# A change to a kernel

A Trainium2 kernel in raw Bass. Each change is traced through the code before it is run; then its result is given, and at the end why.

## The inputs

From the reference program:

~~~python
D_MODEL = 1024
BATCH = 1
SEQ = 1024
DEPTH = 1
DEC_BATCH = 1
DEC_SEQ = 256
PAST_LEN = 128
D_MIX = D_MODEL
HY_WIDTH = D_MIX // 2
HY_STREAMS = 3
SHORT_CONV = 3
FILT_BANDS = 16
FILT_EMB = 1 + 2 * FILT_BANDS
FILT_HIDDEN = 64
DECAY_TARGET = 1e-2
FAST_DECAY_PCT = 0.3
SLOW_DECAY_PCT = 1.5
N_HEADS = 8
QK_NOPE = 64
QK_ROPE = 32
QK_DIM = QK_NOPE + QK_ROPE
V_DIM = 64
MLA_WIDTH = N_HEADS * V_DIM
Q_LORA = 256
KV_LORA = 128
ROPE_THETA = 10000.0
Q_BLOCK = 128
D_FF = 4 * D_MODEL
PLE_DIM = 256
EPS = 1e-6
IN_COLS = HY_STREAMS * HY_WIDTH + Q_LORA + KV_LORA + QK_ROPE
kernel_name = "hymba_hyena_mla_encoder"
F32 = jnp.float32
~~~

The reference program's inputs, by name, type and shape:

~~~text
x_prompt: float32 [1, 1024, 1024]
x_sample: float32 [1, 256, 1024]
p_prompt: float32 [1, 1, 1024, 256]
p_sample: float32 [1, 1, 256, 256]
attn_norm_w: float32 [1, 1024]
w_in: float32 [1, 1024, 1952]
conv_w: float32 [1, 3, 1536]
conv_b: float32 [1, 1536]
filt_w1: float32 [1, 33, 64]
filt_b1: float32 [1, 64]
filt_freq: float32 [1, 64]
filt_w2: float32 [1, 64, 64]
filt_b2: float32 [1, 64]
filt_w3: float32 [1, 64, 1024]
filt_bias: float32 [1, 512]
q_a_norm_w: float32 [1, 256]
w_q_b: float32 [1, 256, 768]
kv_a_norm_w: float32 [1, 128]
w_kv_b: float32 [1, 128, 1024]
q_norm_w: float32 [1, 96]
k_norm_w: float32 [1, 96]
hy_out_norm_w: float32 [1, 512]
mla_out_norm_w: float32 [1, 512]
w_out: float32 [1, 1024, 1024]
mlp_norm_w: float32 [1, 1024]
w_mlp1: float32 [1, 1024, 4096]
w_mlp2: float32 [1, 4096, 1024]
w_ple_gate: float32 [1, 1024, 1024]
w_ple_proj: float32 [1, 256, 1024]
ple_norm_w: float32 [1, 1024]
~~~

## The kernel

This version passes the check below. Parts that the changes do not touch are left out, as marked.

~~~python
import math
from contextlib import ExitStack
import numpy as np
import concourse.bass as bass
from concourse import mybir
F32 = mybir.dt.float32
F32R = mybir.dt.float32r
ALU = mybir.AluOpType
ACT = mybir.ActivationFunctionType
AX = mybir.AxisListType
P = 128
D = 1024
LP, LS = 1024, 256
T = LP + LS
KD = D // P
HW = 512
CT = HW // P
NH, ROPE, QK = 8, 32, 96
EPS = 1e-6
BANK = 512
TOKENS = [(0, 512), (512, 512), (1024, 256)]
TZ = T + 1
SEG = [(0, 0, LP), (LP + 1, LP, LS)]
B_IN = 0
B_ATT = B_IN + 16
B_OUT = B_ATT + 9
# ... lines 27 to 29 left out
B_END = B_GATE + 8
J_IN = 0
# ... lines 32 to 38 stand in the diff
ADDED = [[1, 2] + [2 * m + 1 for m in range(2, 8)], [3, 4] + [2 * m + 2 for m in range(2, 8)]]
J_MLP = J_D + 21
# ... lines 41 to 56 left out
class Steps:
    def __init__(self, eng, sem):
        self.eng, self.sem, self.start, self.count = eng, sem, 0, 0
    def did(self, ins):
        ins.then_inc(self.sem, 1)
        self.count += 1
    def settle(self, but=0):
        self.eng.wait_ge(self.sem, self.start + self.count - but)
    def link(self, ins):
        self.did(ins)
        self.settle()
    def enter(self, i, per):
        self.before, self.per = self.start + self.count, per
        self.start, self.count = i * per + self.before, 0
    def leave(self, times):
        assert self.count == self.per, (self.count, self.per)
        self.start, self.count = self.before + times * self.per, 0
def build(nc, A, OUT):
    with ExitStack() as ctx:
        def sem(name):
            return ctx.enter_context(nc.semaphore(name))
        SLAB = 212448
        ctx.enter_context(nc.sbuf_tensor("slab", [P, SLAB // 4], F32))
        BASE = 16512
        def at(name, cols, offset, dt=F32, parts=P):
            assert offset % 32 == 0 and offset + 4 * cols <= SLAB - 32, (name, offset + 4 * cols)
            return nc.alloc_sbuf_tensor_at(name, [parts, cols], dt, offset=BASE + offset)
        TB, GB = 4 * T, 4 * BANK
        PRM, LSUM, NMAX, CON, RING = 0, 384, 704, 736, 1760
        R1 = RING + 6 * 4096
        R2 = R1 + 16 * TB
        ZB = -(-CT * 4 * TZ // 32) * 32
        R3 = R2 + 2 * ZB
        R4 = R3 + 4 * TB
        prm = at("prm", NPARAM, PRM)
# ... lines 92 to 97 stand in the diff
        ones, ident = con[:, 0:P], con[:, P:2 * P]
        wst = [at(f"wst{s}", 1024, RING + 4096 * s) for s in range(2)]
        wh = [at(f"wh{s}", 1024, RING + 4096 * (2 + s), F32R) for s in range(2)]
        wl = [at(f"wl{s}", 1024, RING + 4096 * (4 + s), F32R) for s in range(2)]
# ... lines 102 to 106 left out
        def par(name, k=0):
            return prm[:, PCOL[name] + k:PCOL[name] + k + 1]
# ... lines 109 to 127 left out
        zc = at("zc", CT * TZ, R2 + ZB)
# ... lines 129 to 145 left out
        om = x0c
        kroped, krsq, tabq = [at(n, T, R3 + k * TB) for k, n in enumerate(["kroped", "krsq", "tabq"])]
        con2 = at("con2", 560, R3 + 3 * TB)
        selq = con2[:, 0:1]
        selk = [con2[:, 8 * k:8 * k + 8] for k in range(1, 6)]
        spread = [con2[0:NH, 48 + P * k:48 + P * (k + 1)] for k in range(4)]
# ... lines 152 to 157 stand in the diff
        ql = [at(f"ql{s}", T, R1 + (8 + s) * TB, F32R) for s in range(2)]
        kh = [at(f"kh{s}", T, R1 + (10 + s) * TB, F32R) for s in range(2)]
        kl = [at(f"kl{s}", T, R1 + (12 + s) * TB, F32R) for s in range(2)]
        vs = at("vs", 10 * 256, R1 + 14 * TB, F32R)
        ex = [at(f"ex{s}", LP, R4 + 4096 * s) for s in range(2)]
        pth = [at(f"pth{s}", 8 * 256, R4 + 8192 + 8192 * s, F32R) for s in range(2)]
        ptl = [at(f"ptl{s}", 8 * 256, R4 + 24576 + 8192 * s, F32R) for s in range(2)]
        csq0, csq1, cf0, cf1, cf2, cf3 = [at(n, T, R4 + 8192 + k * TB) for k, n in
                                          enumerate(["csq0", "csq1", "cf0", "cf1", "cf2", "cf3"])]
        csq, cf, ksq = [csq0, csq1], [cf0, cf1, cf2, cf3], [csq0, csq1, cf0, cf1]
# ... lines 168 to 173 stand in the diff
        xhl = at("xhl", 8 * T, R2, F32R)
        xh = [tok(xhl, k) for k in range(4)] + [tok(XH, k) for k in range(4)]
# ... lines 176 to 182 left out
        ps = ctx.enter_context(nc.psum_tensor("ps", [P, 8 * BANK], F32))
        def acc(j):
            s = j % 2 * 3 * BANK
            return ps[:, s:s + T]
        def bank(k, n=BANK):
            return ps[:, k * BANK:k * BANK + n]
        def sub(t, k):
            return t[:, k * P:(k + 1) * P]
        prm_in, filt_in, decay_in = sem("prm_in"), sem("filt_in"), sem("decay_in")
        w_in0, w_in1 = sem("w_in0"), sem("w_in1")
        w_loaded = [w_in0, w_in1]
        w_hi, w_lo = sem("w_hi"), sem("w_lo")
        mm_done, acc_free = sem("mm_done"), sem("acc_free")
        dve_step = sem("dve_step")
        filt_mm, filt_arg, filt_sin, y_ready = sem("filt_mm"), sem("filt_arg"), sem("filt_sin"), sem("y_ready")
        kern_ev = sem("kern_ev")
        y_hi, y_lo, spec_mm, spec_free = sem("y_hi"), sem("y_lo"), sem("spec_mm"), sem("spec_free")
        table_in = [sem(f"table_in{k}") for k in range(4)]
        table_hi, table_lo = sem("table_hi"), sem("table_lo")
        kst_out0, kst_out1, kf_in0, kf_in1 = sem("kst_out0"), sem("kst_out1"), sem("kf_in0"), sem("kf_in1")
        kst_out, kf_in = [kst_out0, kst_out1], [kf_in0, kf_in1]
        x_in = [sem(f"x_in{k}") for k in range(KD)]
        x_sq, x_sum, x_hi, x_lo = sem("x_sq"), sem("x_sum"), sem("x_hi"), sem("x_lo")
        z_ready, zt_mm, zt_ev, hy_done = sem("z_ready"), sem("zt_mm"), sem("zt_ev"), sem("hy_done")
# ... lines 207 to 213 stand in the diff
        s_mm, s_max, s_exp, t_mm, t_hi, t_lo, pv_mm, o_cp, o_ev = [
            sem(n) for n in ("s_mm", "s_max", "s_exp", "t_mm", "t_hi", "t_lo", "pv_mm", "o_cp", "o_ev")]
        linv_ready, pst_in = sem("linv_ready"), sem("pst_in")
        xr_in = [sem(f"xr_in{k}") for k in range(KD)]
        ss_ready = sem("ss_ready")
        n_sq, n_sum, n_rt, n_hi, n_lo = [sem(n) for n in ("n_sq", "n_sum", "n_rt", "n_hi", "n_lo")]
# ... lines 220 to 230 stand in the diff
                sp.dma_start(wst[slot][:, :], A["wb"][bass.ds(b, 1)].rearrange("a p c -> p (a c)")
                             ).then_inc(w_loaded[slot], 16)
# ... lines 233 to 238 stand in the diff
                sp.dma_start(stage[g % 4], A["tab"][g][:, 0:BANK]).then_inc(table_in[g % 4], 16)
            sp.dma_start(feat[:, :], A["feat"]).then_inc(filt_in, 16)
# ... lines 241 to 265 left out
            sp.wait_ge(w_lo, 16)
            for n, (g, inverse) in enumerate(TABLES):
# ... lines 268 to 271 left out
                if not inverse:
                    if g >= 2:
# ... lines 274 to 289 stand in the diff
                sp.dma_start(tok(X, k), tok(A["xT"], k)).then_inc(xr_in[k], 16)
            with sp.Fori(0, 35) as i:
# ... lines 292 to 306 left out
        def _(act):
            fn = nc.scalar.activation
            def split(b, free=None, landed=None):
                act.wait_ge(w_loaded[b % 2], 16 * (b // 2 + 1) if landed is None else landed)
                if free is not None:
                    act.wait_ge(*free)
                fn(wh[b % 2][:, :], wst[b % 2][:, :], ACT.Copy).then_inc(w_hi, 1)
            def split_in(i, per, b, free):
                split(b, free, i * (8 * per) + 16 * (b // 2 + 1))
            def roots(job, n, done, cols=10, col=0, slot=None):
# ... lines 317 to 322 stand in the diff
            for layer in range(2):
                act.wait_ge(filt_arg, layer + 1)
                fn(fhid[:, :], farg[:, :], ACT.Sin).then_inc(filt_sin, 1)
            def spectrum_out(g):
# ... lines 327 to 329 left out
                fn(kst[g % 2][:, :], ps[:, g % 2 * 1024:g % 2 * 1024 + 1024], ACT.Copy).then_inc(spec_free, 1)
# ... lines 331 to 399 left out
            for g in range(8, 12):
                if g < GROUPS:
                    p_part(g, g % 2)
# ... lines 403 to 410 stand in the diff
            def key_squares(pair):
                act.wait_ge(mm_done, J_K + pair + 1)
# ... lines 413 to 419 stand in the diff
            fn(kroped[96:128, :], kroped[64:96, :], ACT.Copy).then_inc(kr_u, 1)
            act.wait_ge(mm_done, J_K + 5)
# ... lines 422 to 477 stand in the diff
                for c, o, n in SEG:
                    q = k % CT * TZ + c
                    ins = fn(XH[:, k * T + o:k * T + o + n], src[:, q:q + n], ACT.Identity, scale=w)
                ins.then_inc(n_hi, 1)
            def mixer_square(k, dst):
                for c, o, n in SEG:
                    q = k % CT * TZ + c
                    ins = fn(dst[:, o:o + n], (zc if k < CT else om)[:, q:q + n], ACT.Square)
                ins.then_inc(n_sq, 1)
# ... lines 487 to 498 stand in the diff
            side_root(0, HW)
            for k in range(CT):
                act.wait_ge(acc_free, SPREAD[k] + 1)
# ... lines 502 to 579 left out
            for m in range(KD):
# ... lines 581 to 589 left out
                fn(dsq[:, :], acc(j), ACT.Sigmoid).then_inc(acc_free, 1)
# ... lines 591 to 593 left out
        def _(pool):
            G = nc.gpsimd
            def lo_part(k, src, n):
                th, tl = tables[k]
                pool.wait_ge(table_hi, n)
                G.tensor_tensor(tl, src, th.bitcast(F32), ALU.subtract).then_inc(table_lo, 1)
            for g in range(GROUPS):
                lo_part(g % 4, stage[g % 4], g + 1)
# ... lines 602 to 607 stand in the diff
            st = Steps(dve, dve_step)
# ... lines 609 to 614 stand in the diff
                st.link(V.reciprocal(rinv[:, col:col + 10], root[:, col:col + 10]))
# ... lines 616 to 618 left out
            def tell(s):
                st.settle()
                dve.sem_inc(s, 1)
            def tt(o, a, b, op):
                st.did(V.tensor_tensor(o, a, b, op))
            def axpy(o, c, a, b, op=ALU.add):
                st.did(V.scalar_tensor_tensor(o, a, c, b, ALU.mult, op))
            def scale(o, a, c):
                st.did(V.tensor_scalar(o, a, c, None, ALU.mult))
# ... lines 628 to 634 left out
            for layer in range(2):
                bias, freq = par("filt_b1" if layer == 0 else "filt_b2"), par("filt_freq")
# ... lines 637 to 864 left out
            for g in range(8, GROUPS):
                product(g, g % 2, 80)
                dve.wait_ge(p_lo, g - 1)
# ... lines 868 to 874 stand in the diff
            I_ = lambda r: w[5 + 2 * (r - 1)]
            yt = zT[:, :].rearrange("p (c t) -> p c t", c=CT)
# ... lines 877 to 963 left out
            def gated(k):
                for c, o, n in SEG:
                    q = slice(k * TZ + c, k * TZ + c + n)
                    axpy(zc[:, q], par("filt_bias", k), zc[:, q], yt[:, k, o:o + n])
                st.settle()
# ... lines 969 to 976 stand in the diff
            def keys(pair):
# ... lines 978 to 986 left out
            V.tensor_tensor(krsq[:, :], tok(lat, 3), tok(lat, 3), ALU.mult).then_inc(kr_t, 1)
            dve.wait_ge(tab_in, 32)
            V.scalar_tensor_tensor(crot[:, :], tok(lat, 3), par("kr_norm"), ctab[:, :], ALU.mult, ALU.mult
# ... lines 990 to 996 stand in the diff
            dve.wait_ge(kr_u, 1)
            V.tensor_tensor(kroped[64:96, :], crot[64:96, :], cshift[64:96, :], ALU.add).then_inc(kr_s, 1)
            dve.wait_ge(kr_u, 2)
            dve.wait_ge(k_rt, 1)
# ... lines 1001 to 1082 stand in the diff
                src, w = (zc, par("hy_norm", k)) if k < CT else (om, par("mla_norm", k - CT))
                dve.wait_ge(n_hi, k + 1)
                for c, o, n in SEG:
                    q = k % CT * TZ + c
                    ins = V.scalar_tensor_tensor(XL[:, k * T + o:k * T + o + n], src[:, q:q + n], w,
# ... lines 1088 to 1249 left out
        def _(pe):
            mm = nc.tensor.matmul
            def passes(out, terms, first=True, last=True):
                n = len(terms)
                for k, ((ah, al), (bh, bl)) in enumerate(terms):
                    mm(out, ah, bh, start=first and k == 0, stop=False)
                    mm(out, ah, bl, start=False, stop=False)
                    ins = mm(out, al, bh, start=False, stop=last and k == n - 1)
                return ins
            def weights_ready(b):
                pe.wait_ge(w_lo, b + 1)
            def slot_ready(j):
                if not (isinstance(j, int) and j < 2):
                    pe.wait_ge(acc_free, j - 1)
            def linear(j, jslot, slot, subs, xs, waits=(), first=True, last=True, aside={}):
                if first:
                    slot_ready(j)
                for k, (s, (xh, xl)) in enumerate(zip(subs, xs)):
                    if waits:
                        pe.wait_ge(*waits[k])
                    for a, b in ((wh, xh), (wh, xl), (wl, xh)):
                        for o, n in TOKENS:
                            ins = mm(acc(jslot)[:, o:o + n], sub(a[slot], s), b[:, o:o + n],
                                     start=(first and k == 0 and a is wh and b is xh),
                                     stop=(last and k == len(subs) - 1 and a is wl))
                    if last and k == len(subs) - 1:
                        ins.then_inc(mm_done, 1)
                    for step in aside.get(k, ()):
                        step()
            def sums(j, jslot, squares, col=0, vec=None):
                for t in range(10):
                    ins = mm(acc(jslot)[:, col + t:col + t + 1], sub(squares, t), ones[:, 0:1] if vec is None else vec,
                             start=True, stop=True)
                return ins
# ... lines 1284 to 1379 left out
            lx = [(tok(LH, k), tok(LL, k)) for k in range(3)]
# ... lines 1381 to 1387 left out
            for o, n in TOKENS:
                for k, t in enumerate(ksq + [krsq]):
                    ins = mm(acc(J_K + 4)[0:NH, o:o + n], selk[k], t[:, o:o + n], start=(k == 0), stop=(k == 4))
# ... lines 1391 to 1470 stand in the diff
                ins = nc.tensor.transpose(acc(J_D)[0:NH, t * P:(t + 1) * P], lsum[:, t * NH:(t + 1) * NH], ident)
            ins.then_inc(mm_done, 1)
# ... lines 1473 to 1621 left out
    wb = np.zeros((B_END, 8, P, P), np.float32)
# ... lines 1623 to 1625 left out
    cols = [w_in[:, a:b] for a, b in order] + [np.concatenate([both, both], 1)]
    for c in range(CT):
        for part in (1, 2, 0):
# ... lines 1629 to 1636 left out
        wb[B_ATT, p] = kv[:, :, 0:64].reshape(P, P)
# ... lines 1638 to 1672 left out
def kernel(**inputs):
# ... lines 1674 to 1678 left out
    tabq, tabk = rotary_tables()
# ... lines 1680 to 1689 left out
    }
# ... lines 1691 to 1696 stand in the diff
    y = run_bass_kernel_spmd(nc, [arrays], core_ids=[0]).results[0]["yT"]
    y = np.asarray(y).reshape(P, KD, T).transpose(2, 1, 0).reshape(T, D)
    return np.ascontiguousarray(y[:LP])[None], np.ascontiguousarray(y[LP:])[None]
~~~

## The check

Each version is built for the chip and then run in the instruction-level simulator with its race detector on. The run must end, and the outputs must be finite and agree with the reference within bounds. A version can fail by a data race, a semaphore race, a deadlock, NaN or inf, wrong values, a read of memory that it has not written, or a refusal by the build. The simulator fills memory that was never written with NaN and refuses most reads of bytes that still belong to an earlier tile.

## Change 1, to the kernel above

~~~diff
--- before.py
+++ after.py
@@ -32,7 +32,7 @@
 J_LAT = J_IN + 18
 J_K = J_LAT + 3
 J_ATT = J_K + 5
-J_D = J_ATT + 24
+J_D = J_ATT
 SPREAD = [J_D + 2 + k for k in range(4)]
 W_OUT = [[J_D + 1, J_D + 6] + [J_D + 5 + 2 * m for m in range(2, 8)],
          [J_D + 7, J_D + 8] + [J_D + 6 + 2 * m for m in range(2, 8)]]
@@ -92,6 +92,8 @@
         lsum = at("lsum", 10 * NH, LSUM)
         nmax = at("nmax", 2, NMAX)
         con = at("con", 2 * P, CON)
+        qms = at("qms", 20, R4 + 8 * TB + 224)
+        mhalf = at("mhalf", 10, R4 + 8 * TB + 320)
         root = at("root", 20, R4 + 8 * TB)
         rinv = at("rinv", 20, R4 + 8 * TB + 96)
         gmax = at("gmax", 2, R4 + 8 * TB + 192)
@@ -152,6 +154,8 @@
         headsel = at("headsel", 2 * P, R3 + 3 * TB + 2304, parts=NH)
         oc = at("oc", 256, R3 + 3 * TB + 3328, parts=64)
         kinv = kroped[0:NH, :]
+        qsq = krsq
+        cfc = [wst[s][:, BANK:2 * BANK] for s in range(2)]
         LH = at("LH", 3 * T, R1, F32R)
         LL = at("LL", 3 * T, R1 + 3 * TB, F32R)
         qh = [at(f"qh{s}", T, R1 + (6 + s) * TB, F32R) for s in range(2)]
@@ -168,6 +172,8 @@
         crot, cshift = cf2, cf3
         ctab = at("ctab", T, R1 + 6 * TB)
         ctab2 = at("ctab2", T, R1 + 7 * TB)
+        vs0 = at("vs0", 10 * 256, R2 + ZB, F32R)
+        vs_ = [vs0, vs]
         linv = at("linv", T, R1 + 15 * TB, parts=NH)
         dsq, dss, drc, dt = [at(n, T, R3 + k * TB) for k, n in enumerate(["dsq", "dss", "drc", "dt"])]
         X = at("X", KD * T, R4)
@@ -207,7 +213,11 @@
         p_ready, p_hi, p_lo, inv_mm, inv_ev = [sem(n) for n in ("p_ready", "p_hi", "p_lo", "inv_mm", "inv_ev")]
         tab_in, con2_in, lat_n, lat_hi, lat_lo = [sem(n) for n in ("tab_in", "con2_in", "lat_n", "lat_hi", "lat_lo")]
         kr_t, kr_u, kr_s = sem("kr_t"), sem("kr_u"), sem("kr_s")
-        c_sq, c_rt, c_f, c_hi, c_lo, v_hi = [sem(n) for n in ("c_sq", "c_rt", "c_f", "c_hi", "c_lo", "v_hi")]
+        pq_mm, c_sq, c_f, c_hi, c_lo = [sem(n) for n in ("pq_mm", "c_sq", "c_f", "c_hi", "c_lo")]
+        qs_mm, qs_ev, rinv_ready, half_ready = [sem(n) for n in ("qs_mm", "qs_ev", "rinv_ready", "half_ready")]
+        ks_mm, v_mm, v_hi, v_lo = [sem(n) for n in ("ks_mm", "v_mm", "v_hi", "v_lo")]
+        hz_ready, hz_out = sem("hz_ready"), sem("hz_out")
+        hz_in = [sem(f"hz_in{k}") for k in range(CT)]
         k_sq, k_rt, kinv_ready, headsel_ready = [sem(n) for n in ("k_sq", "k_rt", "kinv_ready", "headsel_ready")]
         diag_ready, mix_add = sem("diag_ready"), sem("mix_add")
         side_mm, side_free, res_ready = sem("side_mm"), sem("side_free"), sem("res_ready")
@@ -220,11 +230,14 @@
         h_v, h_hi, h_lo = sem("h_v"), sem("h_hi"), sem("h_lo")
         pp_sq, sig_used, y_done, y_out = sem("pp_sq"), sem("sig_used"), sem("y_done"), sem("y_out")
         block = ctx.enter_context(nc.Block())
-        QT = [(h, t) for h in range(2) for t in range(10)]
-        NHALF = [2 if t < 8 else 1 for _, t in QT]
-        FIRST = [sum(NHALF[:s]) for s in range(21)]
-        def halves(s):
-            return [(FIRST[s] + e, 4 * e, 4) for e in range(2)] if QT[s][1] < 8 else [(FIRST[s], 0, 2)]
+        CHUNK = [(0, 512, 0, 4), (512, 512, 4, 8), (1024, 256, 8, 10)]
+        def om_col(o):
+            return o if o < LP else o + 1
+        def half_count(n):
+            return n // 10 * 18 + (2 * (n % 10) if n % 10 < 8 else 8 + n % 10)
+        def halves(n):
+            k = half_count(n)
+            return [(k, 0, 4), (k + 1, 4, 4)] if n % 10 < 8 else [(k, 0, 2)]
         @block.sync
         def _(sp):
             def load_block(b, slot):
@@ -233,6 +246,10 @@
             def load_next(b, slot):
                 sp.wait_ge(w_lo, b - 1)
                 load_block(b, slot)
+            def load_att(b):
+                if b >= B_ATT + 2:
+                    sp.wait_ge(w_lo, b - 1)
+                sp.dma_start(wst[b % 2][:, 0:BANK], A["wb"][b][:, 0:BANK]).then_inc(w_loaded[b % 2], 16)
             def load_forward(g):
                 if g >= 4:
                     sp.wait_ge(table_lo, g - 3)
@@ -274,16 +291,24 @@
                         sp.wait_ge(spec_free, GROUPS + g - 1)
                     sp.dma_start(kfr[g % 2][:, :], A["kf"][g]).then_inc(kf_in[g % 2], 16)
             sp.wait_ge(table_lo, 3 * GROUPS)
-            load_block(B_ATT, B_ATT % 2)
-            load_block(B_ATT + 1, (B_ATT + 1) % 2)
+            load_att(B_ATT)
+            load_att(B_ATT + 1)
             sp.wait_ge(hy_done, 1)
             sp.dma_start(ctab[:, :], A["tabk"]).then_inc(tab_in, 16)
             sp.dma_start(ctab2[:, :], A["tabq"]).then_inc(tab_in, 16)
             sp.wait_ge(kr_t, 2)
             sp.dma_start(con2[:, :], A["con2"]).then_inc(con2_in, 16)
-            with sp.Fori(0, 4) as i:
-                load_next(i * 2 + (B_ATT + 2), B_ATT % 2)
-                load_next(i * 2 + (B_ATT + 3), (B_ATT + 1) % 2)
+            load_att(B_ATT + 2)
+            for k in range(CT):
+                sp.wait_ge(hz_ready, k + 1)
+                sp.dma_start(A["hz"][k], zc[:, k * TZ:(k + 1) * TZ]).then_inc(hz_out, 16)
+            for b in range(B_ATT + 3, B_ATT + 9):
+                load_att(b)
+            sp.wait_ge(pv_mm, 30)
+            for k in range(CT):
+                sp.dma_start(zc[:, k * TZ:(k + 1) * TZ], A["hz"][k]).then_inc(hz_in[k], 16)
+            sp.wait_ge(c_lo, 48)
+            load_next(B_OUT, B_OUT % 2)
             load_next(B_OUT + 1, (B_OUT + 1) % 2)
             sp.wait_ge(o_ev, 40)
             for k in range(KD):
@@ -317,6 +342,11 @@
                 act.wait_ge(mm_done, job + 1)
                 fn(root[:, col:col + cols], acc(job if slot is None else slot)[:, col:col + cols], ACT.Sqrt,
                    bias=par("eps"), scale=1.0 / n).then_inc(done, 1)
+            def split_att(b, free=None):
+                act.wait_ge(w_loaded[b % 2], 16 * (b // 2 + 1))
+                if free is not None:
+                    act.wait_ge(*free)
+                fn(wh[b % 2][:, 0:BANK], wst[b % 2][:, 0:BANK], ACT.Copy).then_inc(w_hi, 1)
             def table_part(k, landed):
                 act.wait_ge(table_in[k], landed)
                 fn(tables[k][0], stage[k], ACT.Copy).then_inc(table_hi, 1)
@@ -403,8 +433,8 @@
                 inverse_out(g - 2, g % 2, Y[:, (g - 2) * 1024:(g - 1) * 1024])
                 if g < GROUPS:
                     z_table(g, 1)
-            split(B_ATT)
-            split(B_ATT + 1)
+            split_att(B_ATT)
+            split_att(B_ATT + 1)
             act.wait_ge(hy_done, 1)
             for k in (2, 0, 1):
                 fn(tok(LH, k), tok(lat, k), ACT.Copy).then_inc(lat_hi, 1)
@@ -413,7 +443,7 @@
                 fn(ksq[pair][:, :], acc(J_K + pair), ACT.Square).then_inc(k_sq, 1)
             for pair in range(4):
                 key_squares(pair)
-            split(B_ATT + 2, (mm_done, J_K + 4))
+            split_att(B_ATT + 2, (mm_done, J_K + 4))
             act.wait_ge(kr_t, 2)
             fn(cshift[64:96, :], crot[96:128, :], ACT.Copy).then_inc(kr_u, 1)
             act.wait_ge(kr_s, 1)
@@ -422,56 +452,75 @@
             act.wait_ge(lat_lo, 3)
             fn(kinv, acc(J_K + 4)[0:NH, :], ACT.Sqrt, bias=prm[0:NH, PCOL["eps"]:PCOL["eps"] + 1],
                scale=1.0 / QK).then_inc(k_rt, 1)
-            def output_lo(p, g):
-                act.wait_ge(pv_mm, p * 10 + (g + 1))
+            def output_lo(g):
+                act.wait_ge(pv_mm, g + 1)
                 if g:
-                    act.wait_ge(o_ev, p * 10 + g)
-                fn(oc[:, :], ps[64:128, (6 + g % 2) * BANK:(6 + g % 2) * BANK + 256], ACT.Copy).then_inc(o_cp, 1)
-            qh_kh = [qh[0], kh[0], qh[1], kh[1]]
-            with act.Fori(0, 4) as p:
-                def query_square(h):
-                    act.wait_ge(mm_done, p * 6 + (J_ATT + 2 * h + 1))
-                    fn(csq[h][:, :], acc(J_ATT + 2 * h), ACT.Square).then_inc(c_sq, 1)
-                def operand_hi(n):
-                    act.wait_ge(c_f, p * 4 + (n + 1))
-                    fn(qh_kh[n][:, :], cf[n][:, :], ACT.Copy).then_inc(c_hi, 1)
-                query_square(0)
-                operand_hi(0)
-                query_square(1)
-                operand_hi(1)
-                operand_hi(2)
-                roots(p * 6 + (J_ATT + 4), QK, c_rt, cols=20, slot=J_ATT + 4)
-                operand_hi(3)
-                def exponentials(s):
-                    h, t = QT[s]
-                    n = LP if t < 8 else LS
-                    act.wait_ge(s_max, p * 20 + (s + 1))
-                    if s >= 2:
-                        act.wait_ge(t_mm, p * 36 + FIRST[s - 1])
-                    fn(ex[s % 2][:, 0:n], ps[:, s % 2 * 1024:s % 2 * 1024 + n], ACT.Exp,
-                       bias=nmax[:, s % 2:s % 2 + 1], scale=rinv[:, h * 10 + t:h * 10 + t + 1],
-                       accum_out=lsum[:, bass.ds(p * 2 + (t * NH + h), 1)]).then_inc(s_exp, 1)
-                exponentials(0)
-                act.wait_ge(mm_done, p * 6 + (J_ATT + 6))
-                fn(vs[:, :].rearrange("p (t h s c) -> p t h s c", t=10, h=2, s=2)[:, :, :, 0, :],
-                   acc(J_ATT + 5).rearrange("p (t h c) -> p t h c", t=10, h=2), ACT.Copy).then_inc(v_hi, 1)
-                for s in range(20):
-                    g, u = s // 2, s % 2
-                    if g >= 2 and u == 0:
-                        act.wait_ge(pv_mm, p * 10 + (g - 1))
-                    for k, kt, kn in halves(s):
-                        act.wait_ge(t_mm, p * 36 + (k + 1))
-                        fn(pth[g % 2][:, :].rearrange("p (k q) -> p k q", k=8)[:, kt:kt + kn, u * P:(u + 1) * P],
-                           bank(4 + k % 2, kn * P).rearrange("p (k q) -> p k q", k=kn), ACT.Copy).then_inc(t_hi, 1)
-                    if s + 1 < 20:
-                        exponentials(s + 1)
-                    if s >= 3 and s % 2 == 1:
-                        output_lo(p, s // 2 - 1)
-                    if s == 4:
-                        split_in(p, 2, B_ATT + 3, (mm_done, p * 6 + (J_ATT + 3)))
-                    if s == 10:
-                        split_in(p, 2, B_ATT + 4, (mm_done, p * 6 + (J_ATT + 6)))
-                output_lo(p, 9)
+                    act.wait_ge(o_ev, g)
+                fn(oc[:, :], ps[64:128, 6 * BANK:6 * BANK + 256], ACT.Copy).then_inc(o_cp, 1)
+            def query_square(j, i):
+                o, n, _, _ = CHUNK[i]
+                act.wait_ge(pq_mm, 3 * j + i + 1)
+                if j and i == 0:
+                    act.wait_ge(qs_mm, j)
+                fn(qsq[:, o:o + n], bank(7, n), ACT.Square).then_inc(c_sq, 1)
+            def operand_hi(j, i):
+                o, n, _, _ = CHUNK[i % 3]
+                act.wait_ge(c_f, 6 * j + i + 1)
+                if j >= 2 and i == 0:
+                    act.wait_ge(s_mm, 10 * (j - 1))
+                dst = (qh if i < 3 else kh)[j % 2]
+                fn(dst[:, o:o + n], cfc[i % 2][:, 0:n], ACT.Copy).then_inc(c_hi, 1)
+            def value_hi(p, i):
+                o, n, ta, tb = CHUNK[i]
+                act.wait_ge(v_mm, 3 * p + i + 1)
+                if p == 0 and i == 0:
+                    act.wait_ge(hz_out, 16 * CT)
+                if p >= 2 and i == 0:
+                    act.wait_ge(pv_mm, 10 * (p - 1))
+                fn(vs_[p % 2][:, :].rearrange("p (t h s c) -> p t h s c", t=10, h=2, s=2)[:, ta:tb, :, 0, :],
+                   bank(7, n).rearrange("p (t h c) -> p t h c", t=tb - ta, h=2), ACT.Copy).then_inc(v_hi, 1)
+            def prepare(j, t):
+                if 1 <= t <= 3:
+                    operand_hi(j, t - 1)
+                if t < 3:
+                    query_square(j, t)
+                if 5 <= t <= 7:
+                    operand_hi(j, t - 2)
+                if t >= 7 and j % 2 == 0:
+                    value_hi(j // 2, t - 7)
+            def exponentials(n):
+                h, t = n // 10, n % 10
+                w = LP if t < 8 else LS
+                act.wait_ge(s_max, n + 1)
+                if n >= 2:
+                    act.wait_ge(t_mm, half_count(n - 1))
+                fn(ex[n % 2][:, 0:w], ps[:, n % 2 * 1024:n % 2 * 1024 + w], ACT.Exp,
+                   bias=nmax[:, n % 2:n % 2 + 1], scale=rinv[:, h % 2 * 10 + t:h % 2 * 10 + t + 1],
+                   accum_out=lsum[:, t * NH + h:t * NH + h + 1]).then_inc(s_exp, 1)
+            for t in range(10):
+                prepare(0, t)
+            exponentials(0)
+            for n in range(80):
+                h, t, g, u = n // 10, n % 10, n // 2, n % 2
+                if g >= 2 and u == 0:
+                    act.wait_ge(pv_mm, g - 1)
+                for k, kt, kn in halves(n):
+                    act.wait_ge(t_mm, k + 1)
+                    fn(pth[g % 2][:, :].rearrange("p (k q) -> p k q", k=8)[:, kt:kt + kn, u * P:(u + 1) * P],
+                       bank(4 + k % 2, kn * P).rearrange("p (k q) -> p k q", k=kn), ACT.Copy).then_inc(t_hi, 1)
+                if n + 1 < 80:
+                    exponentials(n + 1)
+                if n >= 3 and u == 1:
+                    output_lo(g - 1)
+                if h < 7:
+                    prepare(h + 1, t)
+                if h in (0, 2, 4) and t == 5:
+                    split_att(B_ATT + 3 + h, (pq_mm, 3 * h + 6))
+                if h in (0, 2, 4) and t == 8:
+                    split_att(B_ATT + 4 + h, (v_mm, 3 * (h // 2) + 3))
+                if h == 7 and t in (2, 5):
+                    split(B_OUT + t // 5, (pq_mm, 24) if t == 2 else (v_mm, 12))
+            output_lo(39)
             act.wait_ge(o_ev, 40)
             def mixer_hi(k):
                 src, w = (zc, par("hy_norm", k)) if k < CT else (om, par("mla_norm", k - CT))
@@ -487,12 +536,16 @@
             def side_root(q, n):
                 act.wait_ge(side_mm, 3 * q + 1)
                 fn(root[:, 0:10], bank(6)[:, 0:10], ACT.Sqrt, bias=par("eps"), scale=1.0 / n).then_inc(n_rt, 1)
+            act.wait_ge(hz_in[0], 16)
             mixer_square(0, dss)
+            act.wait_ge(hz_in[1], 16)
             mixer_square(1, dsq)
             mixer_hi(0)
+            act.wait_ge(hz_in[2], 16)
             mixer_square(2, drc)
             mixer_hi(1)
             act.wait_ge(mix_add, 1)
+            act.wait_ge(hz_in[3], 16)
             mixer_square(3, dsq)
             mixer_hi(2)
             mixer_hi(3)
@@ -602,6 +655,24 @@
             for n, (g, inverse) in enumerate(TABLES):
                 k = 2 * (g % 2) + inverse
                 lo_part(k, stage[k], GROUPS + n + 1)
+            def operand_lo(j, i):
+                o, n, _, _ = CHUNK[i % 3]
+                pool.wait_ge(c_hi, 6 * j + i + 1)
+                hi, lo = (qh, ql) if i < 3 else (kh, kl)
+                G.tensor_tensor(lo[j % 2][:, o:o + n], cfc[i % 2][:, 0:n], hi[j % 2][:, o:o + n].bitcast(F32),
+                                ALU.subtract).then_inc(c_lo, 1)
+            for j in range(NH):
+                for i in range(3):
+                    operand_lo(j, i)
+                pool.wait_ge(qs_ev, j + 1)
+                if j == 0:
+                    pool.wait_ge(half_ready, 1)
+                if j >= 2:
+                    pool.wait_ge(s_exp, 10 * (j - 1))
+                G.tensor_tensor(rinv[:, j % 2 * 10:j % 2 * 10 + 10], qms[:, j % 2 * 10:j % 2 * 10 + 10],
+                                mhalf[:, :], ALU.pow).then_inc(rinv_ready, 1)
+                for i in range(3, 6):
+                    operand_lo(j, i)
         @block.vector
         def _(dve):
             V = nc.vector
@@ -609,6 +680,10 @@
             def split(b, slot):
                 dve.wait_ge(w_hi, b + 1)
                 V.tensor_tensor(wl[slot][:, :], wst[slot][:, :], wh[slot][:, :].bitcast(F32),
+                                ALU.subtract).then_inc(w_lo, 1)
+            def split_att(b):
+                dve.wait_ge(w_hi, b + 1)
+                V.tensor_tensor(wl[b % 2][:, 0:BANK], wst[b % 2][:, 0:BANK], wh[b % 2][:, 0:BANK].bitcast(F32),
                                 ALU.subtract).then_inc(w_lo, 1)
             def diagonal(d, col=0):
                 st.settle()
@@ -868,7 +943,7 @@
                 product_sum(g, g % 2, False)
                 product_lo(g - 1, 1 - g % 2)
             product_lo(9, 1)
-            split(B_ATT, B_ATT % 2)
+            split_att(B_ATT)
             dve.wait_ge(inv_ev, 10)
             w = [tiles(Y, k) for k in range(20)]
             R_ = lambda r: w[4 + 2 * (r - 1)]
@@ -969,8 +1044,8 @@
                 for c, o, n in SEG:
                     q = slice(k * TZ + c, k * TZ + c + n)
                     tt(zc[:, q], zc[:, q], x0c[:, q], ALU.mult)
-                st.settle()
-            split(B_ATT + 1, (B_ATT + 1) % 2)
+                tell(hz_ready)
+            split_att(B_ATT + 1)
             for q, k in enumerate((2, 0, 1)):
                 dve.wait_ge(lat_hi, q + 1)
                 V.tensor_tensor(tok(LL, k), tok(lat, k), tok(LH, k).bitcast(F32), ALU.subtract).then_inc(lat_lo, 1)
@@ -990,7 +1065,7 @@
                                    ).then_inc(kr_t, 1)
             gated(2)
             keys(2)
-            split(B_ATT + 2, B_ATT % 2)
+            split_att(B_ATT + 2)
             gated(3)
             keys(3)
             scale(tabq[:, :], ctab2[:, :], par("q_norm"))
@@ -1001,82 +1076,93 @@
             st.link(V.reciprocal(kinv, kinv))
             tell(kinv_ready)
             dve.sem_inc(acc_free, 1)
-            with dve.Fori(0, 4) as p:
-                st.enter(p, 29)
-                lo, hi = [ql[0], kl[0], ql[1], kl[1]], [qh[0], kh[0], qh[1], kh[1]]
-                for h in range(2):
-                    scale(headsel[:, h * P:(h + 1) * P], ones[0:NH, :], ident[0:NH, bass.ds(p * 2 + h, 1)])
-                tell(headsel_ready)
-                def query(h):
-                    dve.wait_ge(c_sq, p * 2 + (h + 1))
-                    V.tensor_tensor(cf[2 * h][:, :], acc(J_ATT + 2 * h), tabq[:, :], ALU.mult).then_inc(c_f, 1)
-                    dve.wait_ge(c_f, p * 4 + (2 * h + 1))
-                    dve.sem_inc(acc_free, 1)
-                def key(h):
-                    dve.wait_ge(mm_done, p * 6 + (J_ATT + 2 * h + 2))
-                    r = acc(J_ATT + 2 * h + 1)
-                    for c, o, n in SEG:
-                        tt(cf[2 * h + 1][0:64, o:o + n], om[64 * h:64 * h + 64, bass.ds(p * TZ + c, n)],
-                           r[64 * h:64 * h + 64, o:o + n],
-                           ALU.mult)
-                    tt(cf[2 * h + 1][64:128, :], kroped[64:128, :], r[64:128, :], ALU.mult)
-                    tell(c_f)
-                    dve.sem_inc(acc_free, 1)
-                def lo_part(n):
-                    dve.wait_ge(c_hi, p * 4 + (n + 1))
-                    V.tensor_tensor(lo[n][:, :], cf[n][:, :], hi[n][:, :].bitcast(F32), ALU.subtract).then_inc(c_lo, 1)
-                query(0)
-                key(0)
-                lo_part(0)
-                query(1)
-                lo_part(1)
-                key(1)
-                lo_part(2)
-                dve.wait_ge(c_rt, p + 1)
-                st.did(V.reciprocal(rinv[:, :], root[:, :]))
-                tell(acc_free)
-                def output(g):
-                    h, gi = g // 5, g % 5
-                    dve.wait_ge(o_cp, p * 10 + (g + 1))
-                    V.tensor_tensor(om[64 * h:64 * h + 64, bass.ds(p * TZ + (256 * gi if gi < 4 else LP + 1), 256)],
-                                    bank(6 + g % 2, 256)[0:64, :], oc[:, :], ALU.add).then_inc(o_ev, 1)
-                def greatest(s):
-                    h, t = QT[s]
-                    n = LP if t < 8 else LS
-                    dve.wait_ge(s_mm, p * 20 + (s + 1))
-                    if s >= 2:
-                        dve.wait_ge(s_exp, p * 20 + (s - 1))
-                    st.link(V.tensor_reduce(gmax[:, s % 2:s % 2 + 1], ps[:, s % 2 * 1024:s % 2 * 1024 + n], AX.X,
-                                            ALU.max))
-                    V.tensor_scalar(nmax[:, s % 2:s % 2 + 1], gmax[:, s % 2:s % 2 + 1],
-                                    rinv[:, h * 10 + t:h * 10 + t + 1], -1.0, ALU.mult, ALU.mult).then_inc(s_max, 1)
-                greatest(0)
-                lo_part(3)
-                dve.wait_ge(v_hi, p + 1)
-                v5 = vs[:, :].rearrange("p (t h s c) -> p t h s c", t=10, h=2, s=2)
-                V.tensor_tensor(v5[:, :, :, 1, :], acc(J_ATT + 5).rearrange("p (t h c) -> p t h c", t=10, h=2),
-                                v5[:, :, :, 0, :].bitcast(F32), ALU.subtract).then_inc(acc_free, 1)
-                dve.wait_ge(acc_free, p * 6 + (J_ATT + 6))
-                greatest(1)
-                for s in range(20):
-                    g, u = s // 2, s % 2
-                    for k, kt, kn_ in halves(s):
-                        dve.wait_ge(t_hi, p * 36 + (k + 1))
-                        q = (slice(None), slice(kt, kt + kn_), slice(u * P, (u + 1) * P))
-                        V.tensor_tensor(ptl[g % 2][:, :].rearrange("p (k q) -> p k q", k=8)[q],
-                                        bank(4 + k % 2, kn_ * P).rearrange("p (k q) -> p k q", k=kn_),
-                                        pth[g % 2][:, :].rearrange("p (k q) -> p k q", k=8)[q].bitcast(F32),
-                                        ALU.subtract).then_inc(t_lo, 1)
-                    if s + 2 < 20:
-                        greatest(s + 2)
-                    if s >= 3 and s % 2 == 1:
-                        output(s // 2 - 1)
-                    if s == 4:
-                        split(p * 2 + (B_ATT + 3), (B_ATT + 1) % 2)
-                    if s == 10:
-                        split(p * 2 + (B_ATT + 4), B_ATT % 2)
-                output(9)
-                st.leave(4)
+            V.memset(mhalf[:, :], -0.5).then_inc(half_ready, 1)
+            def query(j, i):
+                o, n, _, _ = CHUNK[i]
+                dve.wait_ge(c_sq, 3 * j + i + 1)
+                if 6 * j + i >= 2:
+                    dve.wait_ge(c_lo, 6 * j + i - 1)
+                V.tensor_tensor(cfc[i % 2][:, 0:n], bank(7, n), tabq[:, o:o + n], ALU.mult).then_inc(c_f, 1)
+            def query_sums(j):
+                dve.wait_ge(qs_mm, j + 1)
+                V.tensor_scalar(qms[:, j % 2 * 10:j % 2 * 10 + 10], bank(7, 10), 1.0 / QK, par("eps"),
+                                ALU.mult, ALU.add).then_inc(qs_ev, 1)
+            def key(j, i):
+                o, n, _, _ = CHUNK[i]
+                p, e = j // 2, j % 2
+                rows = slice(64 * e, 64 * e + 64)
+                dst = cfc[(i + 3) % 2]
+                dve.wait_ge(ks_mm, 3 * j + i + 1)
+                dve.wait_ge(c_lo, 6 * j + i + 2)
+                V.tensor_tensor(dst[0:64, 0:n], om[rows, p * TZ + om_col(o):p * TZ + om_col(o) + n],
+                                ps[rows, 7 * BANK:7 * BANK + n], ALU.mult)
+                V.tensor_tensor(dst[64:128, 0:n], kroped[64:128, o:o + n], ps[64:128, 7 * BANK:7 * BANK + n],
+                                ALU.mult).then_inc(c_f, 1)
+            def value_lo(p, i):
+                o, n, ta, tb = CHUNK[i]
+                v5 = vs_[p % 2][:, :].rearrange("p (t h s c) -> p t h s c", t=10, h=2, s=2)
+                dve.wait_ge(v_hi, 3 * p + i + 1)
+                V.tensor_tensor(v5[:, ta:tb, :, 1, :], bank(7, n).rearrange("p (t h c) -> p t h c", t=tb - ta, h=2),
+                                v5[:, ta:tb, :, 0, :].bitcast(F32), ALU.subtract).then_inc(v_lo, 1)
+            def prepare(j, t):
+                if t == 0:
+                    if j >= 2:
+                        dve.wait_ge(ks_mm, 3 * (j - 1))
+                    scale(headsel[:, j % 2 * P:(j % 2 + 1) * P], ones[0:NH, :], ident[0:NH, j:j + 1])
+                    tell(headsel_ready)
+                if t < 3:
+                    query(j, t)
+                elif t == 3:
+                    query_sums(j)
+                elif t < 7:
+                    key(j, t - 4)
+                elif j % 2 == 0:
+                    value_lo(j // 2, t - 7)
+            def output(g):
+                h, gi = g // 5, g % 5
+                dve.wait_ge(o_cp, g + 1)
+                c = h // 2 * TZ + (256 * gi if gi < 4 else LP + 1)
+                V.tensor_tensor(om[64 * (h % 2):64 * (h % 2) + 64, c:c + 256],
+                                bank(6, 256)[0:64, :], oc[:, :], ALU.add).then_inc(o_ev, 1)
+            def greatest(n):
+                h, t = n // 10, n % 10
+                w = LP if t < 8 else LS
+                dve.wait_ge(s_mm, n + 1)
+                if n >= 2:
+                    dve.wait_ge(s_exp, n - 1)
+                if t == 0:
+                    dve.wait_ge(rinv_ready, h + 1)
+                st.link(V.tensor_reduce(gmax[:, n % 2:n % 2 + 1], ps[:, n % 2 * 1024:n % 2 * 1024 + w], AX.X,
+                                        ALU.max))
+                V.tensor_scalar(nmax[:, n % 2:n % 2 + 1], gmax[:, n % 2:n % 2 + 1],
+                                rinv[:, h % 2 * 10 + t:h % 2 * 10 + t + 1], -1.0, ALU.mult, ALU.mult
+                                ).then_inc(s_max, 1)
+            for t in range(10):
+                prepare(0, t)
+            greatest(0)
+            greatest(1)
+            for n in range(80):
+                h, t, g, u = n // 10, n % 10, n // 2, n % 2
+                for k, kt, kn_ in halves(n):
+                    dve.wait_ge(t_hi, k + 1)
+                    q = (slice(None), slice(kt, kt + kn_), slice(u * P, (u + 1) * P))
+                    V.tensor_tensor(ptl[g % 2][:, :].rearrange("p (k q) -> p k q", k=8)[q],
+                                    bank(4 + k % 2, kn_ * P).rearrange("p (k q) -> p k q", k=kn_),
+                                    pth[g % 2][:, :].rearrange("p (k q) -> p k q", k=8)[q].bitcast(F32),
+                                    ALU.subtract).then_inc(t_lo, 1)
+                if n + 2 < 80:
+                    greatest(n + 2)
+                if n >= 3 and u == 1:
+                    output(g - 1)
+                if h < 7:
+                    prepare(h + 1, t)
+                if h in (0, 2, 4) and t == 5:
+                    split_att(B_ATT + 3 + h)
+                if h in (0, 2, 4) and t == 8:
+                    split_att(B_ATT + 4 + h)
+                if h == 7 and t in (2, 5):
+                    split(B_OUT + t // 5, (B_OUT + t // 5) % 2)
+            output(39)
             dve.wait_ge(s_exp, 80)
             dve.wait_ge(o_ev, 40)
             def mixer_lo(k):
@@ -1391,80 +1477,111 @@
             ins.then_inc(mm_done, 1)
             pe.wait_ge(lat_lo, 3)
             pe.wait_ge(kr_u, 2)
-            with pe.Fori(0, 4) as p:
-                def jp(n):
-                    return p * 6 + (J_ATT + n)
-                A_, B_ = (B_ATT + 1) % 2, B_ATT % 2
-                weights_ready(p * 2 + (B_ATT + 1))
-                for h in range(2):
-                    linear(jp(2 * h), J_ATT + 2 * h, A_, (2 * h, 2 * h + 1), lx[0:2])
-                    if h == 0:
-                        pe.wait_ge(kinv_ready, 1)
-                        pe.wait_ge(headsel_ready, p + 1)
-                    slot_ready(jp(2 * h + 1))
-                    for o, n in TOKENS:
-                        ins = mm(acc(J_ATT + 2 * h + 1)[:, o:o + n], headsel[:, h * P:(h + 1) * P], kinv[:, o:o + n],
-                                 start=True, stop=True)
-                    ins.then_inc(mm_done, 1)
-                slot_ready(jp(4))
-                pe.wait_ge(c_sq, p * 2 + 2)
-                for h in range(2):
-                    ins = sums(jp(4), J_ATT + 4, csq[h], col=10 * h, vec=selq)
-                ins.then_inc(mm_done, 1)
-                def scores(s):
-                    h, t = QT[s]
-                    if s >= 2:
-                        pe.wait_ge(s_exp, p * 20 + (s - 1))
-                    if s == 0:
-                        pe.wait_ge(c_lo, p * 4 + 2)
-                        pe.wait_ge(acc_free, p * 6 + (J_ATT + 5))
-                    if s == 1:
-                        pe.wait_ge(acc_free, p * 6 + (J_ATT + 6))
-                    if s == 10:
-                        pe.wait_ge(c_lo, p * 4 + 4)
-                    keys = [(0, BANK), (BANK, BANK)] if t < 8 else [(LP, LS)]
-                    for a, b in ((qh, kh), (qh, kl), (ql, kh)):
-                        for n, (o, w) in enumerate(keys):
-                            ins = mm(bank(s % 2 * 2 + n, w), sub(a[h], t), b[h][:, o:o + w],
-                                     start=(a is qh and b is kh), stop=(a is ql))
-                    ins.then_inc(s_mm, 1)
-                def turn(s):
-                    pe.wait_ge(s_exp, p * 20 + (s + 1))
-                    for k, kt, kn in halves(s):
-                        if k >= 2:
-                            pe.wait_ge(t_lo, p * 36 + (k - 1))
-                        for e in range(kn):
-                            ins = nc.tensor.transpose(bank(4 + k % 2)[:, e * P:(e + 1) * P],
-                                                      ex[s % 2][:, (kt + e) * P:(kt + e + 1) * P], ident)
-                        ins.then_inc(t_mm, 1)
-                def values(g):
-                    h, gi = g // 5, g % 5
-                    pe.wait_ge(t_lo, p * 36 + FIRST[2 * g + 2])
-                    if g >= 2:
-                        pe.wait_ge(o_ev, p * 10 + (g - 1))
-                    kts = range(8) if gi < 4 else range(8, 10)
-                    for n, kt in enumerate(kts):
-                        for part in (pth, ptl):
-                            ins = mm(bank(6 + g % 2, 256), vs[:, kt * 256 + h * P:kt * 256 + (h + 1) * P],
-                                     part[g % 2][:, n * 256:(n + 1) * 256],
-                                     start=(n == 0 and part is pth), stop=(n == len(kts) - 1 and part is ptl))
-                    ins.then_inc(pv_mm, 1)
-                scores(0)
-                weights_ready(p * 2 + (B_ATT + 2))
-                slot_ready(jp(5))
+            def query(j, i):
+                o, n, _, _ = CHUNK[i]
+                w, e = (B_ATT + 1) % 2, j % 2
+                if i == 0:
+                    weights_ready(B_ATT + 1 + j // 2 * 2)
+                    if j:
+                        pe.wait_ge(c_f, 6 * j)
+                        pe.wait_ge(v_lo, 3 * ((j - 1) // 2 + 1))
+                else:
+                    pe.wait_ge(c_f, 6 * j + i)
+                for k in range(2):
+                    s_ = 2 * e + k
+                    for a, b in ((wh, LH), (wh, LL), (wl, LH)):
+                        ins = mm(bank(7, n), sub(a[w], s_), b[:, k * T + o:k * T + o + n],
+                                 start=(k == 0 and a is wh and b is LH), stop=(k == 1 and a is wl))
+                ins.then_inc(pq_mm, 1)
+            def query_sums(j):
+                pe.wait_ge(c_f, 6 * j + 3)
                 for t in range(10):
-                    ins = passes(acc(J_ATT + 5)[:, t * P:(t + 1) * P],
+                    ins = mm(bank(7)[:, t:t + 1], sub(qsq, t), selq, start=True, stop=True)
+                ins.then_inc(qs_mm, 1)
+            def key_scale(j, i):
+                o, n, _, _ = CHUNK[i]
+                if i == 0:
+                    pe.wait_ge(headsel_ready, j + 1)
+                    pe.wait_ge(qs_ev, j + 1)
+                else:
+                    pe.wait_ge(c_f, 6 * j + 3 + i)
+                mm(bank(7, n), headsel[:, j % 2 * P:(j % 2 + 1) * P], kinv[:, o:o + n], start=True, stop=True
+                   ).then_inc(ks_mm, 1)
+            def value(p, i):
+                _, _, ta, tb = CHUNK[i]
+                b = B_ATT % 2
+                if i == 0:
+                    weights_ready(B_ATT + 2 + 2 * p)
+                    pe.wait_ge(c_f, 12 * p + 6)
+                else:
+                    pe.wait_ge(v_lo, 3 * p + i)
+                for t in range(ta, tb):
+                    ins = passes(bank(7)[:, (t - ta) * P:(t - ta + 1) * P],
                                  [((LH[:, 2 * T + t * P:2 * T + (t + 1) * P], LL[:, 2 * T + t * P:2 * T + (t + 1) * P]),
-                                   (sub(wh[B_], 0), sub(wl[B_], 0)))])
-                ins.then_inc(mm_done, 1)
-                scores(1)
-                for s in range(20):
-                    turn(s)
-                    if s + 2 < 20:
-                        scores(s + 2)
-                    if s >= 2 and s % 2 == 0:
-                        values(s // 2 - 1)
-                values(9)
+                                   (sub(wh[b], 0), sub(wl[b], 0)))])
+                ins.then_inc(v_mm, 1)
+            def prepare(j, t):
+                if t < 3:
+                    query(j, t)
+                elif t == 3:
+                    query_sums(j)
+                elif t < 7:
+                    key_scale(j, t - 4)
+                elif j % 2 == 0:
+                    value(j // 2, t - 7)
+            def scores(n):
+                h, t = n // 10, n % 10
+                if n >= 2:
+                    pe.wait_ge(s_exp, n - 1)
+                else:
+                    pe.wait_ge(acc_free, J_ATT)
+                if t == 0:
+                    pe.wait_ge(c_lo, 6 * h + 6)
+                keys = [(0, BANK), (BANK, BANK)] if t < 8 else [(LP, LS)]
+                q, k = (qh[h % 2], ql[h % 2]), (kh[h % 2], kl[h % 2])
+                for a, b in ((0, 0), (0, 1), (1, 0)):
+                    for m, (o, w) in enumerate(keys):
+                        ins = mm(bank(n % 2 * 2 + m, w), sub(q[a], t), k[b][:, o:o + w],
+                                 start=(a == 0 and b == 0), stop=(a == 1))
+                ins.then_inc(s_mm, 1)
+            def turn(n):
+                pe.wait_ge(s_exp, n + 1)
+                for k, kt, kn in halves(n):
+                    if k >= 2:
+                        pe.wait_ge(t_lo, k - 1)
+                    for e in range(kn):
+                        ins = nc.tensor.transpose(bank(4 + k % 2)[:, e * P:(e + 1) * P],
+                                                  ex[n % 2][:, (kt + e) * P:(kt + e + 1) * P], ident)
+                    ins.then_inc(t_mm, 1)
+            def values(g):
+                h, gi = g // 5, g % 5
+                p, e = h // 2, h % 2
+                pe.wait_ge(t_lo, half_count(2 * g + 2))
+                if g:
+                    pe.wait_ge(o_ev, g)
+                if g % 10 == 0:
+                    pe.wait_ge(v_lo, 3 * p + 3)
+                kts = range(8) if gi < 4 else range(8, 10)
+                for n, kt in enumerate(kts):
+                    for part in (pth, ptl):
+                        ins = mm(bank(6, 256), vs_[p % 2][:, kt * 256 + e * P:kt * 256 + (e + 1) * P],
+                                 part[g % 2][:, n * 256:(n + 1) * 256],
+                                 start=(n == 0 and part is pth), stop=(n == len(kts) - 1 and part is ptl))
+                ins.then_inc(pv_mm, 1)
+            pe.wait_ge(kinv_ready, 1)
+            for t in range(10):
+                prepare(0, t)
+            scores(0)
+            scores(1)
+            for n in range(80):
+                turn(n)
+                if n + 2 < 80:
+                    scores(n + 2)
+                if n >= 2 and n % 2 == 0:
+                    values(n // 2 - 1)
+                if n < 70:
+                    prepare(n // 10 + 1, n % 10)
+            values(39)
             slot_ready(J_D)
             pe.wait_ge(linv_ready, 1)
             for t in range(10):
@@ -1691,6 +1808,7 @@
     nc = bacc.Bacc("TRN2", target_bir_lowering=False, num_devices=1)
     aps = {k: nc.dram_tensor(k, v.shape, F32, kind="ExternalInput").ap()
            for k, v in arrays.items()}
+    aps["hz"] = nc.dram_tensor("hz", (CT, P, TZ), F32, kind="Internal").ap()
     aps["kf"] = nc.dram_tensor("kf", (GROUPS, P, 1024), F32, kind="Internal").ap()
     out = nc.dram_tensor("yT", (P, KD * T), F32, kind="ExternalOutput").ap()
     build(nc, aps, out)
~~~

### Trace

1. The hunks in order:
- J_D = J_ATT, so later job numbers drop by 24.
- New SBUF tensors qms, mhalf and vs0; aliases qsq = krsq and cfc = upper halves of wst.
- New semaphores (pq_mm, qs_mm, ks_mm, v_mm, v_lo, hz_*), plus CHUNK and half_count.
- SP loads half blocks, spills zc to DRAM hz and restores it.
- ACT, DVE and PE attention is unrolled to 80 steps, with preparation of the next head in bank 7 and values in bank 6.
- Pool makes the low parts and rinv.
- The mixer waits on hz_in. DRAM hz is declared.

2. Space. R1 = 1760+24576 = 26336; R2 = 26336+81920 = 108256; ZB = 20512; R3 = 149280; R4 = 169760; R4+8*TB = 210720. root takes +0..80, rinv +96..176, gmax +192..200, qms +224..304 and mhalf +320..360. The end is 211080, under 212416, and offsets are multiples of 32. It fits with no overlap among the printed tensors.

3. Job numbers. J_LAT=18, J_K=21, J_ATT=26. The old J_D=50 and the new 26 are both even, so slot parity holds. The removed loop gave 6 mm_done and 6 acc_free per trip, 24 each, which matches the shift. Does J_D overwrite scores still being read? `slot_ready(J_D)` alone is already met, but PE also waits linv_ready, and DVE goes towards it through `wait_ge(s_exp, 80)` and `wait_ge(o_ev, 40)`. PE itself consumed all t_lo for banks 4 and 5 with the first wait of values(39). Closed.

4. First use of banks. scores(0) and scores(1) wait `acc_free, J_ATT` = 26, raised after the ACT Sqrt and reciprocal of kinv. This frees banks 0 to 5. PE starts on bank 7 after lat_lo 3, kr_u 2 and kinv_ready. The older uses of bank 7 stand in omitted lines.

5. Bank 7 chain. For j=0: query(0,0) gives pq_mm 1, ACT squares (c_sq 1), then DVE multiplies after c_sq (c_f 1), and query(0,1) waits c_f 1. query_sums waits c_f 3; key_scale(0,0) waits qs_ev 1; key_scale(0,1) waits c_f 4; value(0,0) waits c_f 6; value(0,1) waits v_lo 1. query(1,0) waits c_f 6 and v_lo 3. For j=3 the values are c_f 18 and v_lo 6; for j=7, c_f 42 and v_lo 12. ACT and DVE never read together, since c_sq and v_hi separate them.

6. cfc slots. The six pieces per head use slots 0,1,0 then `(i+3)%2` = 1,0,1, thus m%2. Overwriting piece m needs piece m-2 consumed, c_lo >= m-1. query waits 6j+i-1; key waits 6j+i+2 with m=6j+3+i. Both match, and Pool's c_lo follows ACT's c_hi. ACT and Pool read cfc[i%2] for i of 0..5, the same slot. load_att writes only columns 0..511, disjoint from cfc at 512..1023.

7. Does key publish a half-finished operand? The first tensor_tensor carries no increment, the second does. The Trainium skill (PSUM page) describes VectorE's queue as strict FIFO, and its SBUF-visibility warning concerns a next op with no semaphore. Here the increment sits on the later op, whose completion comes after the earlier op's. The mixer's ACT segment loops signal on the last of two writes likewise. Closed.

8. Operands. qh[j%2] is overwritten after s_mm 10(j-1): for j=2, head 0's ten scores; for j=7, 60. PE's first score of a head waits c_lo 6h+6. ql and kl follow c_hi, so they inherit that wait. qh[0] covers ctab and qh[1] covers ctab2; DVE's reads precede kinv and c_f. qsq is krsq, whose last reader is covered by ACT's wait on mm_done J_K+5; later reuse waits qs_mm j.

9. rinv. DVE writes qms = sum/96+eps; Pool raises it to -0.5 after qs_ev and half_ready, equal to the former reciprocal of sqrt. All operands are SBUF, so Pool's PSUM ban is respected. The Trainium skill does not say whether Pool takes pow; this remains a risk. Reuse of rinv waits s_exp 10(j-1). greatest waits rinv_ready h+1 at t=0, and s_max carries it to ACT. qms reuse at j follows DVE's wait rinv_ready j.

10. Weights. B_ATT=16. Blocks 17,19,21,23 serve queries and 18,20,22,24 values. Splits are 19,20 at h=0, 21,22 at h=2, 23,24 at h=4, then 25,26 at h=7. Block 19's hi waits pq_mm 6, block 21 pq_mm 12, block 20 v_mm 3, block 22 v_mm 6, block 25 pq_mm 24, block 26 v_mm 12. All name the last reader of the slot. value(3) at h=5 finds block 24, split at h=4. SP loads 25 and 26 in full after c_lo 48, so every cfc reader has ended.

11. vs0. It covers 2560 columns of zc, inside chunks k=0,1 (2562 columns). value_hi(0,0) waits hz_out 64, the total of all four DMAs, so no partial count passes. p=2 waits pv_mm 10, p=3 pv_mm 20. SP restores after pv_mm 30, when values 20..29 have left vs0. The DRAM read follows hz_out through ACT, PE and SP. hz_in[k] has its own semaphore, and ACT waits it before each square and each mixer_hi; DVE follows n_hi. Does the spill read the pad column 1024 unwritten? gated skips it, and zc's first writers are in omitted lines. The mixer skips it too, so its content cannot reach an output.

12. Counts. half_count(8)=16, (9)=17, (10)=18; (80)=144. ex reuse waits turn(n-2), pth reuse pv_mm g-1. values(g) waits o_ev g, needed because bank 6 is single; oc reuse waits o_ev g too. output(g-1) is issued by DVE at n=2g+1, values(g) by PE at 2g+2.

13. Deadlock. At n=8, scores(10) waits c_lo 12. Its last feeder is key(1,2) at step 6, ACT operand_hi(1,5) at step 7 after exponentials(8), whose s_max comes from greatest(8) at DVE step 6; scores(8) was issued at PE step 6. No cycle. At h=7, SP's c_lo 48 comes from head 7's preparation during h=6, before split(25) at n=72. SP's load 24 waits w_lo 23, met in h=2.

14. Head layout. key reads om head j at om_col (1024 maps to 1025); output writes rows and column block of head h < j, with 256*4+... reaching LP+1 for gi=4. lsum column t*NH+h matches the transposes.

15. Forecast: no fault follows from the printed lines. The riskiest new access is vs0 over zc, closed by `act.wait_ge(hz_out, 16 * CT)` and `sp.wait_ge(pv_mm, 30)`. The residual doubts are Pool pow and the spilled pad column. A pass is expected.

Verdict before the run: it passes the check (chance of passing: 77 in 100).

### Result

The version passed the check. It also gave the right result on a Trainium2 chip.

## Why change 1 passed

A near version deadlocked:

~~~text
DeadlockException: Deadlock detected!
simulate(): machine quiescent with 13 timeline(s) still parked — deadlock:
  Core 0: ACT waits for SP, SP waits for DVE, DVE waits for ACT.
  The program has branches, so an instruction said to be still to come may never run.
  Core 0: ACT is stuck at I-736 (EventSemaphore, just before kernel.py:348): w_in0 (Sem103) is 144 and must be >= 160. SP I-311 (DMACopy, kernel.py:252) would add 16, but comes 1 instruction after I-309, where SP is stuck; 7 more instructions would add to it.
[cut]
~~~

From that version to this one:

~~~diff
--- before.py
+++ after.py
@@ -299,8 +299,9 @@
             sp.wait_ge(kr_t, 2)
             sp.dma_start(con2[:, :], A["con2"]).then_inc(con2_in, 16)
+            load_att(B_ATT + 2)
             for k in range(CT):
                 sp.wait_ge(hz_ready, k + 1)
                 sp.dma_start(A["hz"][k], zc[:, k * TZ:(k + 1) * TZ]).then_inc(hz_out, 16)
-            for b in range(B_ATT + 2, B_ATT + 9):
+            for b in range(B_ATT + 3, B_ATT + 9):
                 load_att(b)
             sp.wait_ge(pv_mm, 30)
~~~

The easiest break is the order on SP around block `B_ATT + 2` = 18. In the printed DVE code, `split_att(B_ATT + 2)` stands between `gated(2)` and `gated(3)`. It waits `w_hi` 19, which ACT raises only after `act.wait_ge(w_loaded[b % 2], 16 * (b // 2 + 1))`, here `w_in0` >= 160. `hz_ready` 4 comes only from `gated(3)`.

The near version loaded block 18 after the four `hz_ready` waits. SP then needed `gated(3)`, DVE needed ACT's split, and ACT needed SP's load. The message shows this ring: `w_in0` is 144 (nine even blocks, 0 to 16), and SP's adding DMA comes after the instruction where SP is stuck. That this is the wait for `hz_ready` 4 is likely; the message does not name the semaphore.

Here `load_att(B_ATT + 2)` stands before the `hz` loop. It waits only `w_lo` 17, and the preceding `kr_t` 2 comes from DVE code before `gated(2)`, so nothing it needs lies behind `gated(3)`. The rule, from the code and the message: an in-order queue must issue a load before it waits for work that needs that load.

The other new reuses are closed too: `vs0` over `zc` by `hz_out` 64 and `pv_mm` 30, and `cfc` by the `c_lo` waits.

The trace in hindsight. Steps 5, 6, 8, 10 and 11 carried the forecast by closing bank 7, `cfc`, the operands, the weight slots and the spilled `zc`. The deadlock check in step 13 took scores(10), `c_lo` 48 and load 24, but not load 18 against the `hz_ready` loop, so the place where the near version hung went untested. Step 4 rested on left-out lines for the older uses of bank 7, and step 11 for the first writers of `zc`. The result settles both doubts of step 15 for this kernel: Pool's `ALU.pow` was accepted and gave right values, on the chip as well, and the simulator accepted the spill of the pad column.

To carry over. When a change adds semaphore waits to a DMA-issuing queue, check for each load behind them whether the engine that must raise the semaphore first needs that load, directly or through a third engine.
